# A change to a kernel

A Trainium2 kernel in raw Bass. Each change is traced through the code before it is run; then its result is given, and at the end why.

## The inputs

From the reference program:

~~~python
D_MODEL = 1024
BATCH = 1
SEQ = 512
DEPTH = 1
CHUNK = 64
SUB_CHUNK = 16
HG_DK = 128
HG_HEADS = D_MODEL // HG_DK
HG_DV = D_MODEL // HG_HEADS
HG_FD = HG_HEADS * HG_DK
HG_DI = HG_HEADS * HG_DV
LB_TAIL_LOGIT = 2.0
GM_BLOCK = 128
GM_WIDTH = D_MODEL
GM_GROUPS = 8
GM_CG = GM_WIDTH // GM_GROUPS
D_FF = -(-8 * D_MODEL // (3 * 256)) * 256
IN_WIDTH = 2 * HG_FD + 2 * HG_DI + 2 * GM_WIDTH + 2 * D_MODEL
IN_SPLITS = (HG_FD, 2 * HG_FD, 2 * HG_FD + HG_DI, 2 * HG_FD + 2 * HG_DI,
             2 * HG_FD + 2 * HG_DI + GM_WIDTH, 2 * HG_FD + 2 * HG_DI + 2 * GM_WIDTH,
             2 * HG_FD + 2 * HG_DI + 2 * GM_WIDTH + D_MODEL)
DEEPNORM_ALPHA = (2.0 * DEPTH) ** 0.25
DEEPNORM_BETA = (8.0 * DEPTH) ** -0.25
LN_EPS = 1e-5
RMS_EPS = 1e-6
_first_inputs = first_inputs
_narrow_inputs = first_inputs
DEPTH_2 = 2
HEAD_DIM = 64
ATTN_Q_HEADS = 8
ATTN_KV_HEADS = 2
ATTN_GROUP = ATTN_Q_HEADS // ATTN_KV_HEADS
ATTN_WIDTH = ATTN_Q_HEADS * HEAD_DIM
WINDOW = 128
def setup_inputs(seed=0):
    out = dict(first_inputs(seed))
    for name, value in second_inputs(seed + 1).items():
        if name != "x":
            out[name + "_2"] = value
    return out
def setup_inputs(seed=0):
    import zlib
    import numpy as np
    out = dict(_drawn_inputs(seed))
    spreads = {}
    factors = {'norm1_g_2': 5.833,
     'attn_q_norm_g_2': 200.0,
     'attn_k_norm_g_2': 200.0,
     'attn_sinks_2': 64.0,
     'rwkv_w2_2': 64.0,
     'rwkv_a0_2': 8.0,
     'rwkv_k_k_2': 200.0,
     'rwkv_k_a_2': 8.0,
     'rwkv_lnx_g_2': 200.0,
     'rwkv_lnx_b_2': 200.0,
     'norm2_g_2': 29.341}
    for name, (base, spread) in spreads.items():
        noise = np.random.default_rng([zlib.crc32(name.encode()), seed]).standard_normal(out[name].shape)
        drawn = base * np.exp(spread * noise) if base else spread * noise
        out[name] = jnp.asarray(drawn.astype(out[name].dtype))
    for name, factor in factors.items():
        out[name] = (out[name] * factor).astype(out[name].dtype)
    return out
~~~

## The kernel

This version passes the check below. Parts that the changes do not touch are left out, as marked.

~~~python
from contextlib import ExitStack
import numpy as np
import concourse.bass as bass
from concourse import mybir
F32, F32R = mybir.dt.float32, mybir.dt.float32r
ALU, ACT, AX = mybir.AluOpType, mybir.ActivationFunctionType, mybir.AxisListType
P = 128
T = 512
D = 1024
DT = D // P
FF = 2816
FT = FF // P
LAYERS = 2
HEADS = 8
CHUNK = 64
NCH = T // CHUNK
SUB = 16
BLK = 128
NBLK = T // BLK
PAIRS = 4
ALPHA = 2.0 ** 0.25
RWKV_DECAY = float(np.exp(np.float32(-0.5)))
KB = 256
FILLS_1 = 32 + 16 + 4 * 8 + 8 + 44 + 24
FILLS_L = 16 + 32 + 4 + 12 + 4 + 4 + 8 + 44 + 24
LEAD = 4
FILLS = FILLS_1 + LAYERS * FILLS_L + LEAD
SQ_KB, ACC_KB = 88, 90
# ... lines 29 to 35 stand in the diff
FILL_AT = [k for k, x in enumerate(ORDER) if x == "F"]
ADA_AT = [k for k, x in enumerate(ORDER) if x == "A"]
ADA_FIRST = 16
ADA_LATER = 32
CHUNKS_1 = 32 + 16 + 4 * 8 + 8 + 44 + 8
CHUNKS_L = 16 + 32 + 8 + 12 + 8 + 8 + 8 + 44 + 8
def columns(sizes):
    at, out = 0, {}
    for name, n in sizes:
        out[name] = at
        at += n
    return out, at
CONST, N_CONST = columns([("ident", 128), ("ones", 128), ("blk1", 128), ("chunk_start", T), ("upper", 64), ("incl", 64),
                          ("lower0", 64), ("level", 6 * 64), ("eye64", 64), ("band", 256),
                          ("dup", 256), ("cd", 4), ("eps", 4)])
TABLE, N_TABLE = columns([("cos", T), ("sin", T), ("dmat", 8 * 128), ("xi", 4 * 128), ("zeta", 4 * 128), ("rot", 128)])
PAR1, N_PAR1 = columns([("c", 8), ("b_ada", 48), ("lb0", 8), ("lb1", 8), ("hg_w", 1), ("gm_w", 8), ("gm_b", 8),
                        ("b_gate", 16), ("ln1_w", 8), ("ln1_b", 8), ("ln2_w", 8), ("ln2_b", 8)])
PAR2, N_PAR2 = columns([("norm1", 8), ("norm2", 8), ("qg", 1), ("kg", 1), ("sinks", 8), ("mu", 14), ("w0", 4), ("a0", 4),
                        ("k_k", 4), ("k_a", 4), ("r_k", 4), ("ln_g", 4), ("ln_b", 4)])
MASKED = -1.0e30
HG = {"ks": 76, "state": 84, "val_t": 88, "kdec_t": 90, "qs": 32, "qi": 34, "kdec": 38, "o": 40, "rstd": 42, "k": 92, "lf": 96,
      "cum": 98, "e1": 100, "st": 104.5, "rows": 106.5}
COND_KB = 108.5
GATE_A_KB = (92, 94, 96, 100, 102, 98, 76, 78)
V_SUM_KB = 98
RP = {"rn": 0, "kk": 8, "kb": 10, "cs": 98, "ei": 84, "ex": 86, "e": 92, "rk": 94}
RC = {"rb0": 0, "rb1": 2, "kr0": 4, "kr1": 8, "n": 40, "m": 42, "q": 44, "u0": 46, "u1": 48, "us": 50, "w": 51,
      "b_t": 92, "k_t": 94, "v_t": 96, "state": 98, "el": 100}
SLOTS = 13
STEP_AT = {1: ("w", 0), 3: ("u", 0), 5: ("y", 0), 7: ("w", 1), 9: ("u", 1), 11: ("y", 1)}
AT = {"rs": 32, "vt": 34, "kd": 36, "kn": 12, "sc": 40, "q": 60, "qs": 104.5}
RQ, RK, RV, RG = 68, 76, 84, 52
RT_H = {"qr": 0, "kr": 2, "qx": 4, "kz": 6, "t1": 8, "t2": 10, "rs": 12, "kz_t": 14}
# ... lines 70 to 83 left out
SCAN = [3] * (SLOTS * NCH // 2) + [3, 3, 3, 3, 2, 2]
# ... lines 85 to 88 left out
def build(nc, dram, out, scratch):
    ctx = ExitStack()
    with ctx:
# ... lines 92 to 94 left out
        def sem(name):
            if name not in sems:
                sems[name] = ctx.enter_context(nc.semaphore(name))
            return sems[name]
# ... lines 99 to 114 left out
        arena = sb("arena", int(ARENA_KB * KB))
# ... lines 116 to 119 left out
        def A(kb, n=T, at=0):
            lo = int(kb * KB)
            if isinstance(at, int):
                return arena[:, lo + at:lo + at + n]
            return arena[:, bass.ds(lo + at, n)]
        def tile(t, n, at):
            return t[:, at:at + n] if isinstance(at, int) else t[:, bass.ds(at, n)]
        def C(name, n, at=0):
            return tile(con, n, CONST[name] + at)
# ... lines 129 to 132 left out
        def P2(l, name, at=0, n=1):
            return tile(par2, n, l * N_PAR2 + PAR2[name] + at)
        def bank(b, n=512, at=0):
            return psum[:, 512 * b + at:512 * b + at + n]
        def region(table):
            return lambda name, n, at=0: A(table[name], n, at)
        hg, rp, rc, at = (region(table) for table in (HG, RP, RC, AT))
# ... lines 140 to 150 left out
        def chunks(ap, c=CHUNK):
            return ap.rearrange("p (a c) -> p a c", c=c)
# ... lines 153 to 159 left out
        fill_done = sem("fill_done")
# ... lines 161 to 167 left out
        def _(sp):
# ... lines 169 to 200 left out
            for l in range(LAYERS):
                f0 = l * FILLS_L + FILLS_1
                entries(first, f0, ADA_LATER)
                for n, e in enumerate(Z_ORDER):
# ... lines 205 to 239 left out
        def _(pe):
# ... lines 241 to 396 left out
            def hgrn_head(h):
# ... lines 398 to 407 left out
                for cc in range(NCH // 2):
                    for s in range(4):
                        for c in (2 * cc, 2 * cc + 1):
                            ins = mm(bank(6, SUB, 64 * cc + SUB * s)[64 * (c % 2):64 * (c % 2) + 64],
                                     hg("ks", 64, (4 * c + s) * 64), hg("qs", SUB, c * CHUNK + s * SUB), start=True, stop=True)
# ... lines 413 to 415 left out
                for c in range(NCH - 1):
# ... lines 417 to 470 left out
            squares_sum(3)
            idle_products(9)
            first_two(88, 22, 0, lambda k: pe.wait_ge(sem("ln_x"), DT + k + 1))
            next_two(88, 22, 0)
            gemm(92, 23, 40)
            gemm2816(132, 33, FT)
            residual_sum(4)
            idle_products(5)
            squares_sum(4)
            idle_products(11)
            for l in range(LAYERS):
                f0, c0 = l * FILLS_L + FILLS_1, l * (CHUNKS_L // 4) + CHUNKS_1 // 4
                gemm_rms(f0, c0, 0, 24 * l, 2 * l, l)
                def z_fill(q):
                    j = q % 4
                    pe.wait_ge(lo_ready, f0 + q + 1)
                    pe.wait_ge(chunk_out[j], c0 + q // 4 + l * SKEW[j])
                    for k in range(DT):
                        ins = blocks(j, XH, XL, bank(j), [k], [k], k == 0, k == DT - 1)
                        if q == 15 and k < DT - 1:
                            ins.then_inc(half_done, 1)
                    ins.then_inc(fill_done, 1)
                def lora(of, rows, x, out):
                    for n in range(4):
                        if out:
                            pe.wait_ge(sem("rw_lev"), 12 * l + 4 * out - 4 + n + 1)
                        mm(bank(4 + n), A(88, 128, of + 128 * n)[rows], A(x)[rows], start=True, stop=True).then_inc(sem("rw_lora"), 1)
                for q in range(4, 16):
                    z_fill(q)
                    if q == 5:
                        pe.wait_ge(sem("rw_act"), 2 * l + 1)
                        pe.wait_ge(sem("lora_in"), 16 * l + 16)
                        lora(0, slice(0, 64), 40, 0)
                    elif q == 7:
# ... lines 505 to 511 stand in the diff
                        ins.then_inc(sem("rp_ss"), 1)
                emitted = [0]
                def fill(n):
                    for _ in range(n):
                        k, part = divmod(emitted[0], 8)
                        b, late = MID_BANK[k], k >= MID_FIRST
                        if part == 0:
                            pe.wait_ge(lo_ready, f0 + (20 if late else 16) + k + 1)
                            pe.wait_ge(chunk_out[b], c0 + l * SKEW[b] + (14 + (k - MID_FIRST) // 2 if late else 4 + k // 4))
                        if k == 0:
                            pe.wait_ge(sem("rms_x"), 24 * l + 8 + part + 1)
                        ins = blocks(k % 4, XH, XL, bank(b), [part], [part], part == 0, part == 7)
                        if part == 7:
                            ins.then_inc(fill_done, 1)
                        emitted[0] += 1
                fill(PREP[0])
                for p in range(PAIRS):
                    pe.wait_ge(sem("rp_rk"), 4 * l + p + 1)
                    mm(bank(4 + p), C("blk1", 128), rp("rk", T, p % 2 * T), start=True, stop=True).then_inc(sem("rp_bn"), 1)
                    fill(PREP[1 + p])
                def by_head(b, at, left, right, n=64, first=True, last=True):
                    for h in range(2):
                        r = slice(64 * h, 64 * h + 64)
                        ins = mm(bank(b, n, at)[r], left[r], right[r], start=first, stop=last)
                    return ins
                def a_of(c, p, n=64):
                    return A(60, n, 2 * T * p + c * 128)
                def r_of(c, p):
                    return A(60, 64, 2 * T * p + 64 + c * 128)
                def b_of(c, p):
                    return A(76, 64, T * p + 64 * c)
                def k_of(c, p):
                    return A(24, 64, T * p + 64 * c)
                def cell(name, e, p, n=64):
                    return rc(name, n, n * (PAIRS * e + p))
                two = [(e, p) for e in range(2) for p in range(PAIRS)]
                def product(b, left, right):
                    for e, p in two:
                        ins = by_head(b, 64 * (PAIRS * e + p), cell(left, e, p), cell(right, e, p))
                    return ins
                def invert(m, slot):
                    u = f"u{m % 2}"
                    if slot == 0:
                        if m:
                            pe.wait_ge(sem("ri_td"), l * 4 + m)
                        for e, p in two:
                            ins = by_head(6 + e, 128 * p, b_of(2 * m + e, p), a_of(2 * m + e, p, 128), 128)
                        ins.then_inc(sem("ri_s"), 1)
                    elif slot == 1:
                        pe.wait_ge(sem("ri_sd"), l * 4 + m + 1)
                        for e, p in two:
                            ins = by_head(6, 64 * (PAIRS * e + p), a_of(2 * m + e, p), b_of(2 * m + e, p))
                        ins.then_inc(sem("ri_n"), 1)
                    if slot in (1, 2):
                        e = slot - 1
                        if e:
                            pe.wait_ge(sem("ri_kd"), l * 8 + 2 * m + 1)
# ... lines 569 to 578 left out
                    elif slot in (3, 5, 7, 9, 11):
# ... lines 580 to 586 left out
                    elif slot == 12:
                        pe.wait_ge(sem("ri_ud"), l * 20 + 5 * m + 5)
                        if m:
                            pe.wait_ge(sem("rs_yd"), l * NCH + 2 * m)
# ... lines 591 to 594 left out
                def step(c, what):
                    m, e = divmod(c, 2)
                    n = l * NCH + c + 1
                    own, other = 4 + e, 5 - e
                    kr, rb, u = f"kr{m % 2}", f"rb{m % 2}", f"u{m % 2}"
                    at = lambda name, p: rc(name, 64, 64 * p)
                    if what == "w":
                        pe.wait_ge(sem("ri_td"), l * 4 + m + 1)
                        pe.wait_ge(sem("rs_st"), l * NCH + c + 1)
                        for p in range(PAIRS):
                            by_head(own, 64 * p, a_of(c, p), at("state", p), last=False)
                            ins = by_head(own, 64 * p, rc(kr, 64, 128 * (PAIRS * e + p)), cell("v_t", e, p), first=False)
                        ins.then_inc(sem("rs_w"), 1)
                    elif what == "u":
# ... lines 609 to 612 left out
                    else:
                        pe.wait_ge(sem("rs_ud"), n)
                        for p in range(PAIRS):
                            by_head(own, 64 * p, at("state", p), r_of(c, p), last=False)
                            by_head(own, 64 * p, at("us", p), cell(rb, e, p), first=False, last=False)
                            ins = by_head(own, 64 * p, cell("v_t", e, p), rc(kr, 64, 128 * (PAIRS * e + p) + 64), first=False)
                        ins.then_inc(sem("rs_y"), 1)
                        if c == NCH - 1:
# ... lines 621 to 627 left out
                pe.wait_ge(sem("rp_done"), l * PAIRS + PAIRS)
                for m in range(NCH // 2):
# ... lines 630 to 635 left out
                k = SLOTS * NCH // 2
                for c in (NCH - 2, NCH - 1):
# ... lines 638 to 641 left out
                pe.wait_ge(sem("rs_yd"), (l + 1) * NCH)
                for h in range(2):
                    for p in (2 * h, 2 * h + 1):
                        ins = mm(bank(4 + p), C("blk1", 128), A(84, T, p * T), start=True, stop=True)
                    ins.then_inc(sem("ro_m"), 1)
                fill(RO[0])
                for h in range(2):
                    pe.wait_ge(sem("ro_s"), 2 * l + h + 1)
                    for p in (2 * h, 2 * h + 1):
                        ins = mm(bank(4 + p), C("blk1", 128), A(44, T, p * T), start=True, stop=True)
# ... lines 652 to 655 left out
                mm(bank(4), C("blk1", 128), at("rs", T), start=True, stop=True).then_inc(sem("at_ss"), 1)
                transposes(5, lambda k: A(14, 128, 128 * k)).then_inc(sem("av_tr"), 1)
                fill(RO[2])
                def query_squares(p):
                    pe.wait_ge(sem("at_sq"), 5 * l + p + 2)
                    mm(bank(7), C("blk1", 128), at("rs", T), start=True, stop=True).then_inc(sem("at_ss"), 1)
# ... lines 662 to 679 left out
                def attend(p):
# ... lines 681 to 737 left out
                    mm(bank(2), C("blk1", 128), rt("kz_t", T), start=True, stop=True).then_inc(sem("rt_var"), 1)
# ... lines 739 to 749 left out
        def _(act):
# ... lines 751 to 786 left out
            def rms_hi(l, name, t):
                fn(XH[:, t * T:(t + 1) * T], H[:, t * T:(t + 1) * T], ACT.Identity, scale=P2(l, name, t)).then_inc(sem("rms_hi"), 1)
# ... lines 789 to 800 left out
            def ln_rstd(n, kb):
                act.wait_ge(sem("ln_var"), n + 1)
                rstd("ln", 5, 1.0 / D, 0, A(kb), "ln_rstd")
# ... lines 804 to 855 left out
            def take_hgrn(i, j, done):
                kb, func = ((0, ACT.Silu), (16, ACT.Silu), (44, ACT.Sigmoid), (60, ACT.Copy))[j]
                fn(A(kb, T, i * T), bank(j), func).then_inc(done, 1)
# ... lines 859 to 864 left out
            def exponentials(h):
# ... lines 866 to 870 left out
                ks = hg("ks", 2048).rearrange("p (c i s) -> p c i s", c=NCH, i=4)
# ... lines 872 to 893 left out
            def gelu(i):
                nc.scalar.drain()
                for kb in (60, 16):
                    fn(A(kb, 2 * T, 2 * i * T), A(kb, 2 * T, 2 * i * T), ACT.Gelu).then_inc(sem("gm_gelu"), 1)
# ... lines 898 to 1013 left out
                    rms_hi(0, "norm1", t)
            for q in range(4):
                fn(A(16, 2 * T, 2 * q * T), H[:, 2 * q * T:(2 * q + 2) * T], ACT.Square).then_inc(sem("ln_sq"), 1)
            for l in range(LAYERS):
                f0, c0 = l * FILLS_L + FILLS_1, l * (CHUNKS_L // 4) + CHUNKS_1 // 4
                ln_exp_tables()
                hi(f0, 0)
                rms_rstd(2 * l)
                act.dma_start(A(88, 1024), dram["lora"][bass.ds(l, 1)].rearrange("a p n -> (a p) n")).then_inc(sem("lora_in"), 16)
                act.preload_act_table(ACT.Sigmoid)
                for j in range(1, 4):
                    hi(f0, j)
                z_hi = lambda q: hi(f0 + q // 4 * 4, q % 4)
                act.wait_ge(sem("rw_mix"), 14 * l + 2)
                fn(A(40)[0:64], A(40)[0:64], ACT.Tanh)
                fn(A(42), A(42), ACT.Sigmoid).then_inc(sem("rw_act"), 1)
                def lora_out(kb, first, func, name=None):
                    for n in range(4):
                        act.wait_ge(sem("rw_lora"), 12 * l + first + n + 1)
                        bias = {"bias": P2(l, name, n)} if name else {}
                        fn(A(kb, T, n * T), bank(4 + n), func, **bias).then_inc(sem("rw_lev"), 1)
                def decays(p):
                    act.wait_ge(sem("rp_cs"), l * PAIRS + p + 1)
                    fn(rp("e", T), rp("cs", T), ACT.Exp, scale=-RWKV_DECAY)
                    fn(rp("ei", T), rp("cs", T), ACT.Exp, scale=RWKV_DECAY)
                    fn(rp("ex", T), rp("ex", T), ACT.Exp, scale=-RWKV_DECAY).then_inc(sem("rp_e"), 1)
                z_hi(4)
                z_hi(5)
                lora_out(76, 0, ACT.Sigmoid, "w0")
                z_hi(6)
                z_hi(7)
                lora_out(44, 4, ACT.Sigmoid, "a0")
                z_hi(8)
                z_hi(9)
# ... lines 1048 to 1065 stand in the diff
                    if t < DT - 1:
                        act.wait_ge(half_done, 19 * l + t + 1)
                    else:
                        act.wait_ge(fill_done, f0 + 16)
                    fn(XH[:, t * T:(t + 1) * T], A(U_KB[t]), ACT.Copy).then_inc(sem("rms_hi"), 1)
                z_hi(15)
                emitted, taken = [0], [0]
                def take(k):
                    f, b = f0 + (20 if k >= MID_FIRST else 16) + k, MID_BANK[k]
                    buffer = A(92, T, 7 * T) if k == MID - 1 else spill_buffer(k)
                    act.wait_ge(fill_done, f + 1)
                    if 3 < k < MID - 1:
                        act.wait_ge(spilled[k % 4], spill_done(l, k - 4))
                    fn(buffer, bank(b), ACT.Sigmoid if GATE_B <= k < GATE_A else ACT.Copy).then_inc(chunk_out[b], 1)
                    hi(f - k % 4, k % 4)
                    if k == MID - 1:
                        return
                    late = k >= MID_FIRST
                    act.wait_ge(chunk_out[b], c0 + l * SKEW[b] + (15 + (k - MID_FIRST) // 2 if late else 5 + k // 4))
                    act.dma_start(scratch[k], buffer).then_inc(spilled[k % 4], 16)
                def takes(n):
                    emitted[0] += n
                    while 8 * (taken[0] + 1) <= emitted[0]:
                        take(taken[0])
                        taken[0] += 1
                takes(PREP[0])
                for p in range(1, PAIRS):
                    decays(p)
                    takes(PREP[p])
                act.preload_act_table(ACT.Sigmoid)
                def step(c, what):
                    n = l * NCH + c + 1
                    own = 4 + c % 2
                    if what == "w":
                        act.wait_ge(sem("rs_w"), n)
                        fn(rc("w", 256), bank(own, 256), ACT.Copy).then_inc(sem("rs_wd"), 1)
                    elif what == "u":
                        act.wait_ge(sem("rs_u"), n)
                        fn(rc("us", 256), bank(own, 256, 256), ACT.Copy).then_inc(sem("rs_ud"), 1)
                    else:
                        act.wait_ge(sem("rs_y"), n)
                        fn(A(84, 4 * T).rearrange("p (a t) -> p a t", a=PAIRS)[:, :, c * CHUNK:c * CHUNK + CHUNK],
                           chunks(bank(own, 256)), ACT.Copy).then_inc(sem("rs_yd"), 1)
                for m in range(NCH // 2):
                    for slot in range(SLOTS):
# ... lines 1111 to 1113 left out
                        if slot == SLOTS - 1:
                            act.wait_ge(sem("ri_t"), l * 4 + m + 1)
                            fn(rc("b_t", T), bank(6), ACT.Copy)
                            fn(rc("k_t", T), bank(7), ACT.Copy)
                            fn(rc("v_t", T), bank(5), ACT.Copy).then_inc(sem("ri_td"), 1)
                        k = SLOTS * m + slot
                        takes(SCAN[k - 1] if k else PREP[-1])
                k = SLOTS * NCH // 2
                for c in (NCH - 2, NCH - 1):
# ... lines 1123 to 1132 left out
                act.wait_ge(sem("rs_y"), l * NCH + NCH)
# ... lines 1134 to 1137 left out
                two_pairs = lambda kb, h: A(kb, 2 * T, 2 * h * T)
# ... lines 1139 to 1184 left out
                def attend(p):
# ... lines 1186 to 1190 left out
                    for hh in range(2):
# ... lines 1192 to 1197 left out
                        fn(small[:, s + 12:s + 16], small[:, s:s + 4], ACT.Exp, bias=P2(l, "sinks", 2 * p + hh)).then_inc(sem("at_p"), 1)
# ... lines 1199 to 1227 left out
                gate = lambda kb, q: fn(A(kb, 2 * T, 2 * q * T), A(kb, 2 * T, 2 * q * T), ACT.Sigmoid).then_inc(sem("gate_s"), 1)
# ... lines 1229 to 1249 left out
        def _(dve):
            tt, ts, stt, cp = nc.vector.tensor_tensor, nc.vector.tensor_scalar, nc.vector.scalar_tensor_tensor, nc.vector.tensor_copy
            def drain():
                nc.vector.drain()
# ... lines 1254 to 1258 left out
            def centred(n, mean):
                dve.wait_ge(sem("ln_sum"), mean)
                for q in range(4):
                    stt(chunks(A(0, 2 * T, 2 * q * T), T), bc(bank(4), 2), -1.0 / D, chunks(Ht(2 * q, 2), T), ALU.mult, ALU.add)\
# ... lines 1263 to 1277 left out
            def residual(f, step, gate, weighted=False):
                for t in range(DT):
                    h = Ht(t, 1)
                    dve.wait_ge(fill_done, f + step * (t + 1))
                    ins = stt(h, bank(t % 4), mod[:, gate + t:gate + t + 1], h, ALU.mult, ALU.add)
# ... lines 1283 to 1288 left out
                    if t == DT - 1:
                        cp(small[:, 48:49], small[:, 48:49]).then_inc(sem("acc"), 1)
                    if weighted:
                        w = lbt[:, 8 + t:9 + t]
                        if t == 0:
                            ins = ts(A(WSUM_KB), h, w, None, ALU.mult)
                        else:
                            ins = stt(A(WSUM_KB), h, w, A(WSUM_KB), ALU.mult, ALU.add)
                        if t == DT - 1:
                            ins.then_inc(sem("acc"), 1)
            def rms_lo(l, name, n0, t):
                dve.wait_ge(sem("rms_hi"), n0 + t + 1)
                s = slice(t * T, (t + 1) * T)
                stt(XL[:, s], Ht(t, 1), P2(l, name, t), XH[:, s].bitcast(F32), ALU.mult, ALU.subtract).then_inc(sem("rms_x"), 1)
# ... lines 1303 to 1348 left out
            ts(lbs[:, 8:16], lbs[:, 0:8], -1.0, 1.0, ALU.mult, ALU.add)
            drain()
            ts(lbt[:, 0:8], lbs[:, 8:16], -1.0, None, ALU.mult)
# ... lines 1352 to 1354 left out
            cp(A(COND_KB, 256).rearrange("p (k c) -> p k c", c=32)[:, :, 0], cond[:]).then_inc(sem("cond"), 1)
            ts(lbt[:, 8:16], P1("ln1_w", 0, 8), 1.0 / D, None, ALU.mult)
# ... lines 1357 to 1359 left out
            ts(lbt[:, 24:25], lbt[:, 24:25], -1.0 / D / D, None, ALU.mult)
            ts(lbt[:, 25:26], lbt[:, 25:26], 1.0 / D, None, ALU.mult)
            drain()
            ts(lbt[:, 16:24], P1("ln1_b", 0, 8), lbt[:, 25:26], None, ALU.subtract)
            centred(0, 1)
            dve.wait_ge(sem("ln_rstd"), 1)
            for q in range(4):
                x = chunks(A(0, 2 * T, 2 * q * T), T)
                tt(x, x, bc(A(RSTD_KB), 2), ALU.mult)
            for k in range(4):
# ... lines 1370 to 1374 left out
                ts(mod[:, 4 * k:4 * k + 4], mod[:, 4 * k:4 * k + 4], 1.0, None, ALU.add)
                drain()
                t0 = 4 * (k - 2)
                for t in range(t0, t0 + 4):
                    ts(A(16, T, t * T), A(0, T, t * T), mod[:, 8 + t:9 + t], mod[:, t:t + 1], ALU.mult, ALU.add).then_inc(sem("ln_u"), 1)
# ... lines 1380 to 1382 left out
            ts(H[:], H[:], ALPHA, None, ALU.mult)
# ... lines 1384 to 1386 left out
            def ks_part(s):
                return hg("ks", 2048).rearrange("p (c i s) -> p c i s", c=NCH, i=4)[:, :, s, :SUB * (s + 1)]
            def sums(h):
                dve.wait_ge(sem("hg_lf"), h + 1)
                nc.vector.tensor_tensor_scan(hg("cum", T), C("chunk_start", T), hg("lf", T), 0.0, ALU.mult, ALU.add)
                drain()
                tt(hg("lf", T), hg("cum", T), hg("lf", T), ALU.subtract)
                drain()
            def exponents(h):
                ref = chunks(hg("lf", T), SUB)[:, :, 0]
                tt(chunks(hg("qs", T), SUB), chunks(hg("cum", T), SUB), each(ref, SUB), ALU.subtract)
                last = chunks(hg("cum", T))[:, :, CHUNK - 1]
                tt(chunks(hg("kdec", T)), each(last, CHUNK), chunks(hg("cum", T)), ALU.subtract).then_inc(sem("hg_ex"), 1)
                for s in range(4):
                    n = SUB * (s + 1)
                    ins = tt(ks_part(s), each(chunks(hg("lf", T))[:, :, SUB * s], n), chunks(hg("cum", T))[:, :, :n], ALU.subtract)
                ins.then_inc(sem("hg_ex"), 1)
            def operands(h):
                buf = h % 2 * T
                q, k = A(0, T, h * T), hg("k", T, buf)
                dve.wait_ge(sem("hg_exp"), 2 * h + 1)
                tt(hg("qs", T), hg("qs", T), q, ALU.mult)
                tt(hg("kdec", T), hg("kdec", T), k, ALU.mult)
                tt(hg("qi", T, buf), hg("e1", T, buf), q, ALU.mult).then_inc(sem("hg_q"), 1)
                dve.wait_ge(sem("hg_exp"), 2 * h + 2)
                for s in range(4):
                    ins = tt(ks_part(s), ks_part(s), chunks(k)[:, :, :SUB * (s + 1)], ALU.mult)
                ins.then_inc(sem("hg_q"), 1)
# ... lines 1415 to 1420 left out
            def hgrn_head(h):
                buf = h % 2 * T
                if h < HEADS - 1:
                    sums(h + 1)
# ... lines 1425 to 1429 left out
                for p0 in (0, 64):
                    r = slice(p0, p0 + 64)
                    ins = tt(chunks(hg("st", T), 128)[r, :, p0:p0 + 64], chunks(bank(6, 256))[r], bc(C("incl", 64)[r], 4), ALU.mult)
# ... lines 1433 to 1438 left out
                for c in range(NCH - 1):
                    e = hg("e1", T, buf)[:, c * CHUNK + CHUNK - 1:c * CHUNK + CHUNK]
                    ins = stt(hg("state", 128, 128 * c + 128), hg("state", 128, 128 * c), e, bank(4 if c % 2 else 7, 128, 128 * (c // 2)), ALU.mult, ALU.add)
                    if c < NCH - 2:
                        drain()
                ins.then_inc(sem("hg_s"), 1)
                if h < HEADS - 1:
                    operands(h + 1)
# ... lines 1447 to 1455 left out
                stt(hg("o", T), bank(5), P1("hg_w"), A(16, T, h * T), ALU.mult, ALU.mult).then_inc(sem("hg_og"), 1)
            dve.wait_ge(sem("const_in"), 80)
            sums(0)
# ... lines 1459 to 1461 left out
            operands(0)
# ... lines 1463 to 1474 left out
            for q in range(4):
                xc = chunks(A(60, 2 * T, 2 * q * T), T)
                stt(xc, bc(bank(4), 2), -1.0 / D, xc, ALU.mult, ALU.add).then_inc(sem("ln_xc"), 1)
# ... lines 1478 to 1480 left out
            ts(mod[:, 32:40], mod[:, 32:40], 1.0, None, ALU.add)
            dve.wait_ge(sem("const_in"), 112)
            nc.vector.memset(chunks(A(32, 1024), 128)[64:128, :, 0:64], 0.0).then_inc(sem("gm_mask"), 1)
# ... lines 1484 to 1497 left out
            for g in range(8):
                dve.wait_ge(sem("gm_sv"), g + 1)
                tt(chunks(A(40), 128), chunks(bank(5 + 2 * (g % 2)), 128), bc(A(36, 128, g * 128), 4), ALU.add)
# ... lines 1501 to 1530 left out
            cp(mean, bank(6))
            drain()
            stt(mean, bank(4), lbt[:, 24:25], mean, ALU.mult, ALU.add)
            drain()
            for t in range(DT):
                stt(A(Q_KB, T, t * T), A(0, T, t * T), P1("ln1_w", t), mean, ALU.mult, ALU.subtract)
            drain()
            dve.wait_ge(sem("ln_rstd"), 3)
            for q in range(4):
                x = chunks(A(Q_KB, 2 * T, 2 * q * T), T)
                tt(x, x, bc(r0, 2), ALU.mult).then_inc(sem("ln_xc"), 1)
            tt(mean, mean, r0, ALU.mult)
            dve.wait_ge(sem("ln_rstd"), 4)
            for t in range(DT):
                stt(A(0, T, t * T), A(Q_KB, T, t * T), lbt[:, 16 + t:17 + t], r1, ALU.add, ALU.mult).then_inc(sem("ln_u"), 1)
                if t:
                    low(DT, t - 1)
            low(DT, DT - 1)
            for t in range(DT):
                stt(Ht(t, 1), A(Q_KB, T, t * T), P1("ln1_b", t), mean, ALU.add, ALU.add)
            drain()
            ts(H[:], H[:], ALPHA, None, ALU.mult)
            ffn(88, 22, 0)
            residual(132, 3, 40)
            centred(4, 5)
            dve.wait_ge(sem("ln_rstd"), 5)
            for q in range(4):
                x = chunks(A(0, 2 * T, 2 * q * T), T)
                tt(x, x, bc(A(RSTD_KB), 2), ALU.mult).then_inc(sem("ln_u"), 1)
            for t in range(DT):
                rms_lo(0, "norm1", 0, t)
            for h in range(2):
                dve.wait_ge(sem("ln_sq"), 20 + 2 * h + 2)
                tt(A(16 + 8 * h, 2 * T), A(16 + 8 * h, 2 * T), A(20 + 8 * h, 2 * T), ALU.add)
            drain()
            tt(A(16, 2 * T), A(16, 2 * T), A(24, 2 * T), ALU.add)
            drain()
            tt(A(ACC_KB), A(16), A(16, T, T), ALU.add).then_inc(sem("acc"), 1)
            for l in range(LAYERS):
                f0, c0 = l * FILLS_L + FILLS_1, l * (CHUNKS_L // 4) + CHUNKS_1 // 4
                def take(q, j, f):
                    dve.wait_ge(fill_done, f)
                    tt(A(12, T, Z_ORDER[q] * T), bank(j), A(R_KB), ALU.mult).then_inc(chunk_out[j], 1)
# ... lines 1574 to 1580 stand in the diff
                    drain()
                    stt(z, d, P2(l, "mu", t), z, ALU.mult, ALU.add).then_inc(sem("rw_mix"), 1)
# ... lines 1583 to 1590 stand in the diff
                    nc.vector.tensor_tensor_scan(rp("cs", T), C("chunk_start", T), SG, 0.0, ALU.mult, ALU.add)
                    drain()
                    tt(rp("ex", T), rp("cs", T), SG, ALU.subtract).then_inc(sem("rp_cs"), 1)
                for q in range(4, 12):
                    take(q, q % 4, f0 + q + 1)
                    normed(q - 4)
# ... lines 1597 to 1645 stand in the diff
                    return chunks(bank(b), 128)
                def invert(m, slot):
                    u, rb, kr = f"u{m % 2}", f"rb{m % 2}", f"kr{m % 2}"
                    if slot == 0:
                        dve.wait_ge(sem("ri_s"), l * 4 + m + 1)
                        for e in range(2):
                            tt(chunks(rc(u, 256, 256 * e)), half(6 + e)[:, :, 0:64], bc(C("level", 64), PAIRS), ALU.mult)
                            ins = tt(chunks(rc(rb, 256, 256 * e)), half(6 + e)[:, :, 64:128], bc(C("incl", 64), PAIRS), ALU.mult)
                        ins.then_inc(sem("ri_sd"), 1)
                        drain()
                        tt(chunks(rc(u, 512)), chunks(rc(u, 512)), bc(C("eye64", 64), 2 * PAIRS), ALU.add)
                    elif slot == 1:
                        dve.wait_ge(sem("ri_n"), l * 4 + m + 1)
                        tt(chunks(rc("m", 512)), chunks(bank(6)), bc(C("lower0", 64), 2 * PAIRS), ALU.mult)
                        cp(rc("n", 512), bank(6))
                        drain()
                        tt(chunks(rc("m", 512)), chunks(rc("m", 512)), bc(C("eye64", 64), 2 * PAIRS), ALU.add).then_inc(sem("ri_nd"), 1)
                    if slot in (1, 2):
                        e = slot - 1
                        dve.wait_ge(sem("ri_k"), l * 8 + 2 * m + e + 1)
                        tt(chunks(rc(kr, 512, 512 * e), 128), half(7), bc(C("upper", 128), PAIRS), ALU.mult).then_inc(sem("ri_kd"), 1)
                    if slot in (2, 4, 6, 8, 10):
                        v = slot // 2
                        dve.wait_ge(sem("ri_q"), l * 20 + 5 * m + v)
                        tt(chunks(rc("q", 512)), chunks(bank(6)), bc(C("level", 64, 64 * v), 2 * PAIRS), ALU.mult).then_inc(sem("ri_qd"), 1)
                    elif slot in (3, 5, 7, 9, 11):
                        v = slot // 2
                        if v < 5:
                            dve.wait_ge(sem("ri_u"), l * 20 + 5 * m + v)
                            tt(rc("m", 512), rc("m", 512), bank(7), ALU.add).then_inc(sem("ri_md"), 1)
                        else:
                            dve.wait_ge(sem("ri_u"), l * 20 + 5 * m + v)
                        tt(rc(u, 512), rc(u, 512), bank(6), ALU.add).then_inc(sem("ri_ud"), 1)
                def step(c):
                    dve.wait_ge(sem("rs_n"), l * (NCH - 1) + c + 1)
                    tt(rc("state", 256), rc("state", 256), bank(5 - c % 2, 256), ALU.add)
                    drain()
                    el = chunks(rc("el", 32), 8)[:, :, c:c + 1].broadcast_to([P, PAIRS, 64])
                    tt(chunks(rc("state", 256)), chunks(rc("state", 256)), el, ALU.mult).then_inc(sem("rs_st"), 1)
                for m in range(NCH // 2):
# ... lines 1686 to 1691 left out
                step(NCH - 2)
                two_pairs = lambda kb, h: A(kb, 2 * T, 2 * h * T)
                for h in range(2):
                    dve.wait_ge(sem("ro_m"), 2 * l + h + 1)
                    stt(two_pairs(92, h), bank(4 + 2 * h, 2 * T), -1.0 / 64, two_pairs(84, h), ALU.mult, ALU.add).then_inc(sem("ro_c"), 1)
                for h in range(2):
                    y = two_pairs(92, h)
                    dve.wait_ge(sem("ro_r"), 2 * l + h + 1)
                    for p in (2 * h, 2 * h + 1):
                        stt(A(92, T, p * T), A(92, T, p * T), P2(l, "ln_g", p), A(24, T, p * T), ALU.mult, ALU.mult)
                    drain()
                    for p in (2 * h, 2 * h + 1):
                        stt(A(92, T, p * T), A(92, T, p * T), P2(l, "ln_b", p), A(16, T, p * T), ALU.add, ALU.add)
# ... lines 1705 to 1711 left out
                stt(at("kn", T), A(12), P2(l, "kg"), at("rs", T), ALU.mult, ALU.mult).then_inc(sem("ak_n"), 1)
# ... lines 1713 to 1731 left out
                def operands(p):
                    n = l * PAIRS + p
                    q, k = A(RQ, T, p * T), A(RK, T, p * T)
                    dve.wait_ge(sem("at_rs"), 5 * l + p + 2)
                    stt(at("qs", T), at("q", T, p * T), P2(l, "qg"), at("rs", T), ALU.mult, ALU.mult).then_inc(sem("at_q"), 1)
                    drain()
                    dve.wait_ge(sem("rt_rot"), n + 1)
                    tt(rt("t1", T), bank(5), TB("sin", T), ALU.mult)
                    stt(rt("t2", T), bank(6), 0.125, TB("sin", T), ALU.mult, ALU.mult).then_inc(sem("rt_t"), 1)
                    tt(rt("qr", T), q, TB("cos", T), ALU.mult)
                    stt(rt("kr", T), k, 0.125, TB("cos", T), ALU.mult, ALU.mult)
                    drain()
                    tt(rt("qr", T), rt("qr", T), rt("t1", T), ALU.add)
                    tt(rt("kr", T), rt("kr", T), rt("t2", T), ALU.add)
                    drain()
                    tt(chunks(rt("kz", T), 128), chunks(rt("kr", T), 128), bc(TB("zeta", 128, 128 * p), 4), ALU.mult)
                    if p:
                        dve.wait_ge(sem("rt_o"), n)
                    tt(chunks(rt("qx", T), 128), chunks(rt("qr", T), 128), bc(TB("xi", 128, 128 * p), 4), ALU.mult).then_inc(sem("rt_qk"), 1)
                def attend(p):
                    n = l * PAIRS + p
                    dve.wait_ge(sem("at_sc"), n + 1)
                    for hh in range(2):
                        s, sc = 24 * hh, lambda w, a=0: at("sc", w, 1024 * hh + a)
                        nc.vector.memset(sc(128), MASKED)
                        stt(sc(128, 128), bank(4 + 2 * hh, 128, 128), 0.125, C("band", 128, 128), ALU.mult, ALU.add)
                        stt(chunks(sc(768, 256), 256), chunks(bank(4 + 2 * hh, 768, 256), 256), 0.125, bc(C("band", 256), 3), ALU.mult, ALU.add)
                        drain()
                        nc.vector.reduce_max(small[:, s + 4:s + 8], chunks(sc(1024), 256), AX.X)
                        drain()
                        ts(small[:, s:s + 4], small[:, s + 4:s + 8], P2(l, "sinks", 2 * p + hh), -1.0, ALU.max, ALU.mult).then_inc(sem("at_m"), 1)
                    dve.wait_ge(sem("rt_sc"), n + 1)
                    for hh in range(2):
                        ins = tt(chunks(rt("st", T, T * hh), 128), chunks(bank(2 + hh), 128), bc(TB("dmat", 128, 128 * (2 * p + hh)), 4), ALU.mult)
                    ins.then_inc(sem("rt_st"), 1)
                    for hh in range(2):
# ... lines 1768 to 1773 left out
                        pb = chunks(at("sc", 1024, 1024 * hh), 256)
                        tt(pb, pb, each(small[:, s + 20:s + 24], 256), ALU.mult).then_inc(sem("at_pn"), 1)
                    dve.wait_ge(sem("rt_kv"), n + 1)
                    tt(chunks(rt("t1", 384), 128), chunks(bank(2, 384), 128), bc(C("blk1", 128), 3), ALU.mult)
                    drain()
                    for b in range(NBLK - 1):
                        ins = stt(rt("state", 128, 128 * b + 128), rt("state", 128, 128 * b), C("cd", 1, p), rt("t1", 128, 128 * b), ALU.mult, ALU.add)
# ... lines 1781 to 1789 left out
                operands(0)
                for p in range(PAIRS):
                    attend(p)
                    if p < PAIRS - 1:
                        operands(p + 1)
# ... lines 1795 to 1816 left out
def shape_constants():
# ... lines 1818 to 1824 left out
    put("blk1", (r[:, None] // 64 == r[None, :] // 64))
    put("chunk_start", np.broadcast_to(np.arange(T)[None] % CHUNK != 0, (P, T)))
# ... lines 1827 to 1833 left out
    key = np.arange(2 * BLK)
    seen = (key[None] > r[:, None]) & (key[None] <= r[:, None] + BLK)
# ... lines 1836 to 1858 left out
def kernel(**inputs):
# ... lines 1860 to 1895 left out
    parts = {"F": list(fills[FILLS_HG:]), "A": list(ada)}
# ... lines 1897 to 1904 left out
    par2 = np.concatenate([np.concatenate(
        [columns_of(a["norm1_g_2"][l]), columns_of(a["norm2_g_2"][l]), twice(a["attn_q_norm_g_2"][l]), twice(a["attn_k_norm_g_2"][l]),
         np.broadcast_to(a["attn_sinks_2"][l][None], (P, HEADS)), columns_of(a["rwkv_shift_mu_2"][l])]
        + [columns_of(a[f"rwkv_{n}_2"][l].reshape(-1)) for n in ("w0", "a0", "k_k", "k_a", "r_k", "lnx_g", "lnx_b")], axis=1)
# ... lines 1909 to 1926 left out
~~~

## The check

Each version is built for the chip and then run in the instruction-level simulator with its race detector on. The run must end, and the outputs must be finite and agree with the reference within bounds. A version can fail by a data race, a semaphore race, a deadlock, NaN or inf, wrong values, a read of memory that it has not written, or a refusal by the build. The simulator fills memory that was never written with NaN and refuses most reads of bytes that still belong to an earlier tile.

## Change 1, to the kernel above

~~~diff
--- before.py
+++ after.py
@@ -29,7 +29,7 @@
 ROW_KB = 36
 Q_KB, WSUM_KB, MEAN_KB, RSTD_KB, RSTD2_KB = 36, 52, 54, 34, 56
 R_KB, U_KB = 94, (68, 70, 72, 74, 101, 103, 105, 107)
-Z_ORDER = [14, 15] + list(range(14))
+Z_ORDER = [14, 15, 6, 7, 8, 9, 2, 3, 4, 5, 0, 1, 10, 11, 12, 13]
 MIX_HI, MIX_LO = (16, 17, 18, 19, 20, 21, 0, 1), range(8, 16)
 FILLS_HG = 34
 ORDER = "FAAFAAFAAFAA"
@@ -505,7 +505,7 @@
                         lora(0, slice(64, 128), 40, 1)
                     elif q == 9:
                         lora(512, slice(0, 128), 42, 2)
-                    elif q == 13:
+                    elif q == 11:
                         pe.wait_ge(sem("rw_act"), 2 * l + 2)
                         for p in range(PAIRS):
                             ins = mm(bank(4 + p), C("blk1", 128), rp("rn", T, p * T), start=True, stop=True)
@@ -1048,18 +1048,18 @@
                 ln_exp_tables()
                 lora_out(52, 8, ACT.Copy)
                 z_hi(10)
-                decays(0)
-                z_hi(11)
-                act.wait_ge(sem("rw_mix"), 14 * l + 10)
+                act.wait_ge(sem("rw_mix"), 14 * l + 6)
                 for p in range(PAIRS):
                     ins = fn(rp("rn", T, p * T), A(24, T, p * T), ACT.Square, scale=P2(l, "k_k", p))
                 ins.then_inc(sem("rw_act"), 1)
-                z_hi(12)
-                z_hi(13)
+                decays(0)
+                z_hi(11)
                 act.wait_ge(sem("rp_mx"), l + 1)
                 fn(rp("rn", 4 * T), rp("rn", 4 * T), ACT.Ln)
                 nc.scalar.drain()
                 fn(rp("rn", 4 * T), rp("rn", 4 * T), ACT.Exp, scale=-0.5).then_inc(sem("rp_rn"), 1)
+                z_hi(12)
+                z_hi(13)
                 z_hi(14)
                 for t in range(DT):
                     act.wait_ge(sem("rms_u"), 8 * l + t + 1)
@@ -1574,7 +1574,9 @@
                 def normed(t):
                     stt(A(U_KB[t]), Ht(t, 1), P2(l, "norm1", t), A(R_KB), ALU.mult, ALU.mult).then_inc(sem("rms_u"), 1)
                 def shift(t, j):
-                    z, d = A(16, T, t * T), A(60, T, j * T)
+                    if t < 0:
+                        return
+                    z, d = A(16, T, t * T), A(64, T, j % 2 * T)
                     drain()
                     tt(d[:, 1:T], z[:, 0:T - 1], z[:, 1:T], ALU.subtract)
                     ts(d[:, 0:1], z[:, 0:1], -1.0, None, ALU.mult)
@@ -1583,8 +1585,7 @@
                 dve.wait_ge(sem("rms_rstd"), 2 * l + 1)
                 for q in range(4):
                     take(q, q, f0 + q + 1)
-                    if q < 2:
-                        shift(Z_ORDER[q] - 2, q)
+                    shift(Z_ORDER[q] - 2, q)
                 def sums(p):
                     SG = A(76, T, p * T)
                     dve.wait_ge(sem("rw_lev"), 12 * l + p + 1)
@@ -1597,49 +1598,55 @@
                     shift(Z_ORDER[q] - 2, q % 4)
                     if q == 9:
                         sums(0)
+                def bonus(p):
+                    dve.wait_ge(sem("rp_bn"), l * PAIRS + p + 1)
+                    tt(A(16, T, p * T), bank(4 + p), A(32, T, p * T), ALU.mult).then_inc(sem("rp_done"), 1)
+                def key(p):
+                    K, AA = A(24, T, p * T), A(44, T, p * T)
+                    dve.wait_ge(sem("rw_lev"), 12 * l + 4 + p + 1)
+                    ts(rp("kb", T), AA, -1.0, P2(l, "k_a", p), ALU.add, ALU.mult)
+                    drain()
+                    stt(rp("kb", T), rp("kb", T), 1.0, K, ALU.add, ALU.mult)
+                    drain()
+                    stt(rp("rk", T, p % 2 * T), A(16, T, p * T), P2(l, "r_k", p), rp("kb", T), ALU.mult, ALU.mult)\
+                        .then_inc(sem("rp_rk"), 1)
+                def operands(p):
+                    R, K = A(16, T, p * T), A(24, T, p * T)
+                    SG, AA = A(76, T, p * T), A(44, T, p * T)
+                    dve.wait_ge(sem("rp_rn"), l + 1)
+                    stt(rp("kk", T), K, P2(l, "k_k", p), rp("rn", T, p * T), ALU.mult, ALU.mult)
+                    drain()
+                    tt(AA, rp("kk", T), AA, ALU.mult)
+                    ar = A(60, 2 * T, p * 2 * T).rearrange("p (c k t) -> p c k t", c=NCH, k=2)
+                    dve.wait_ge(sem("rp_e"), l * PAIRS + p + 1)
+                    stt(ar[:, :, 0, :], chunks(rp("kk", T)), -1.0, chunks(rp("ex", T)), ALU.mult, ALU.mult)
+                    tt(ar[:, :, 1, :], chunks(R), chunks(rp("e", T)), ALU.mult)
+                    cp(rc("el", 8, 8 * p), chunks(rp("e", T))[:, :, CHUNK - 1])
+                    drain()
+                    tt(SG, AA, rp("ei", T), ALU.mult)
+                    tt(K, rp("kb", T), rp("ei", T), ALU.mult)
+                    drain()
+                dve.wait_ge(sem("rp_ss"), l + 1)
+                ts(rp("rn", 4 * T), bank(4, 4 * T), 1e-24, None, ALU.max).then_inc(sem("rp_mx"), 1)
                 for q in range(12, 15):
                     take(q, q % 4, f0 + q + 1)
                     shift(Z_ORDER[q] - 2, q % 4)
-                dve.wait_ge(sem("rp_ss"), l + 1)
-                ts(rp("rn", 4 * T), bank(4, 4 * T), 1e-24, None, ALU.max).then_inc(sem("rp_mx"), 1)
+                    if q == 12:
+                        key(0)
+                    elif q == 13:
+                        operands(0)
                 for t in range(DT):
                     dve.wait_ge(sem("rms_hi"), 24 * l + 8 + t + 1)
                     s = slice(t * T, (t + 1) * T)
                     lo(XL[:, s], A(U_KB[t]), XH[:, s]).then_inc(sem("rms_x"), 1)
                 take(15, 3, f0 + 16)
                 shift(Z_ORDER[15] - 2, 3)
-                def bonus(p):
-                    dve.wait_ge(sem("rp_bn"), l * PAIRS + p + 1)
-                    tt(A(16, T, p * T), bank(4 + p), A(32, T, p * T), ALU.mult).then_inc(sem("rp_done"), 1)
                 drain()
-                for p in range(PAIRS):
-                    n = l * PAIRS + p + 1
-                    R, K = A(16, T, p * T), A(24, T, p * T)
-                    SG, AA = A(76, T, p * T), A(44, T, p * T)
-                    rk = rp("rk", T, p % 2 * T)
-                    if p:
-                        sums(p)
-                    dve.wait_ge(sem("rw_lev"), 12 * l + 4 + p + 1)
-                    ts(rp("kb", T), AA, -1.0, P2(l, "k_a", p), ALU.add, ALU.mult)
-                    drain()
-                    stt(rp("kb", T), rp("kb", T), 1.0, K, ALU.add, ALU.mult)
-                    drain()
-                    stt(rk, R, P2(l, "r_k", p), rp("kb", T), ALU.mult, ALU.mult).then_inc(sem("rp_rk"), 1)
-                    dve.wait_ge(sem("rp_rn"), l + 1)
-                    stt(rp("kk", T), K, P2(l, "k_k", p), rp("rn", T, p * T), ALU.mult, ALU.mult)
-                    drain()
-                    tt(AA, rp("kk", T), AA, ALU.mult)
-                    ar = A(60, 2 * T, p * 2 * T).rearrange("p (c k t) -> p c k t", c=NCH, k=2)
-                    dve.wait_ge(sem("rp_e"), n)
-                    stt(ar[:, :, 0, :], chunks(rp("kk", T)), -1.0, chunks(rp("ex", T)), ALU.mult, ALU.mult)
-                    tt(ar[:, :, 1, :], chunks(R), chunks(rp("e", T)), ALU.mult)
-                    cp(rc("el", 8, 8 * p), chunks(rp("e", T))[:, :, CHUNK - 1])
-                    drain()
-                    tt(SG, AA, rp("ei", T), ALU.mult)
-                    tt(K, rp("kb", T), rp("ei", T), ALU.mult)
-                    drain()
-                    if p:
-                        bonus(p - 1)
+                for p in range(1, PAIRS):
+                    sums(p)
+                    key(p)
+                    operands(p)
+                    bonus(p - 1)
                 bonus(PAIRS - 1)
                 nc.vector.memset(rc("state", 256), 0.0).then_inc(sem("rs_st"), 1)
                 def half(b):
~~~

### Trace

**Step 1. Hunks in order.**
- `Z_ORDER` becomes `[14, 15, 6, 7, 8, 9, 2, 3, 4, 5, 0, 1, 10, 11, 12, 13]`. This alters the destination of the `take`s for q = 2 to 11 and the order of shifts.
- PE: the `rn` sum of squares moves from after `z_fill(13)` to after `z_fill(11)`. It touches banks 4 to 7, `rw_act` and `rp_ss`.
- ACT: the squares wait for `rw_mix` 14l+6 instead of 14l+10. `decays(0)` and `z_hi(11)` follow them, and `z_hi(12)` and `z_hi(13)` follow the Ln/Exp pair.
- DVE `shift`: returns for t < 0, and `d` moves from `A(60, T, j * T)` to `A(64, T, j % 2 * T)`.
- DVE: all of q = 0..3 now shift.
- DVE: `key` and `operands` are split out of the pair loop. The `ALU.max` moves ahead of q = 12. `key(0)` runs after q = 12 and `operands(0)` after q = 13, and the pair loop starts at 1.

**Step 2. Does the new order cover every tile, and do the waits count the right ones?**
`take` writes `A(12, T, Z_ORDER[q] * T)`, and the shift index is Z_ORDER[q] - 2.
- q = 0, 1: t = 12, 13 (40, 42 KB)
- q = 2..5: t = 4..7 (24 to 30 KB)
- q = 6..9: t = 0..3 (16 to 22 KB)
- q = 10, 11: t = -2, -1, skipped
- q = 12..15: t = 8..11 (32 to 38 KB)

That makes 14 `rw_mix` increments, as before. The first two are the lora inputs, matching ACT's 14l+2. The first six add all four key tiles, which are what the Square reads at `A(24, T, p * T)`. The value 14l+6 is right.

**Step 3. Do PE, ACT and DVE deadlock around the moved products?**
- ACT emits `z_hi(10)`, waits for mix 6 (q = 5 on DVE), posts `rw_act`, runs `decays(0)`, then `z_hi(11)`.
- `decays(0)` needs `rp_cs` from `sums(0)`, run at q = 9, whose fill has its high half from the earlier `z_hi(5)`.
- PE runs `z_fill(11)`, whose high half precedes ACT's wait on `rp_mx`, and then the `rn` products.
- DVE finishes q = 11, waits for `rp_ss`, and posts `rp_mx`. Only then does ACT go on to `z_hi(12)`.

No cycle appears in the printed waits. The body of `hi` and the producer of `lo_ready` are left out.

**Step 4. Are banks 4 to 7 free for the products at q = 11?**
Their previous use is `lora(512, ..., 2)` at q = 9. ACT reads it in `lora_out(52, 8, ACT.Copy)`, before the Squares whose last increment is `rw_act`, and PE waits for `rw_act` 2l+2. The ACT queue is strict FIFO by the Trainium skill's PSUM page, so the increment follows those reads. The `ALU.max` then reads banks 4 to 7 after `rp_ss`.

**Step 5. Do the moved `d` buffers collide with `operands(0)`?**
`operands(0)` writes `ar = A(60, 2 * T, 0)`, which is 60 to 64 KB. Later shifts use q = 14 → 64 KB and q = 15 with j = 3 → 66 KB. They are disjoint. Two shifts apart, one `d` is reused: q = 12 and q = 14 both use 64, with the `drain()` that opens shift 13 between. `ar` for p = 1 covers 64 to 68 KB, but it comes after the last shift and a `drain()`. U tiles at 68 to 74 stay clear.

**Step 6. What else does the early `key(0)` write?**
It writes `rp("kb", T)` at 10 KB and `rp("rk", T, p % 2 * T)`. With `RP = {... "rk": 94}` and p = 0, the second is `A(94, 512, 0)`, 94 to 96 KB. The top of the file has `R_KB, U_KB = 94, (...)`. So `rk` of pair 0 and the reciprocal-RMS row occupy the same 2 KB.

Who still reads that row? `take` is `tt(A(12, T, Z_ORDER[q] * T), bank(j), A(R_KB), ALU.mult)`. Before the change every `take` through `take(15, 3, f0 + 16)` preceded the pair loop. Now the DVE order is:
- `take(12)`, reading the true row; `shift(8)`
- `key(0)`: `ts` kb, drain, `stt` kb, drain, `stt(rp("rk", T, 0), ...)` into 94 KB
- `take(13)`: wait `fill_done` f0+14, then `tt` reading 94 KB

`take(13)`, `take(14)` and `take(15)` then read r·r_k·kb instead of the reciprocal RMS. These give Z tiles 11, 12 and 13, which are value tiles t = 9, 10 and 11 at 34, 36 and 38 KB. Nothing printed rewrites the row between, and neither `RP` nor `R_KB` is changed by the diff.

**Step 7. Is the read in `take(13)` even ordered behind the write?**
`key(0)` ends with the `rk` write and `.then_inc(sem("rp_rk"), 1)`, without a drain. The next DVE instructions are the wait on `fill_done` and the `tt`. That wait counts PE's z fills; PE waits for `rp_rk` only after q = 15 and `fill(PREP[0])`, so it carries no order from the `rk` write. The Trainium skill's Vector page says that same-engine read-after-write without a semaphore or an intervening op can read stale data. The kernel itself puts `drain()` between such pairs, as between the two `kb` writes. So the write and the read of 94 KB are an unordered overlapping pair. The values are wrong too if the read sees the new bytes.

**Step 8. Remaining places.**
- `operands(0)` writes `kk` at 8 KB, AA at 44, SG at 76, K at 24 and `el` at 100. ACT's read of K for the Squares is finished once `rp_rn` arrives.
- `e` at 92 KB ends at 94, clear of R.
- `key(2)` reuses 94 KB after `bonus(0)`, which waits for `rp_bn`, so PE has read `rk` 0.
- `kb` is rewritten by `key(1)` after the drain that ends `operands(0)`.
- `bonus(0)` reads V at 32 KB after the last drain.

These close.

**Step 9. Weighing.**
The fault is the overlay of `rk` on the live `R_KB` row. It is met first at `take(13)` in layer 0, in every schedule, as an undrained read after a write on DVE, which the race detector should report during the run. If same-engine pairs go unreported, three value tiles would be scaled by the wrong row and the output comparison would fail with finite values. No deadlock is expected earlier. The forecast is a data race, with wrong values as the second choice.

Verdict before the run: it fails with a data race (chance of passing: 4 in 100).

### Result

The version failed with a data race.

~~~text
RaceCondition: Single-core race (core 0)
READ(arena) without proper synchronization with prior op WRITE(arena) which is DVE instruction #550, but this READ is only synchronized with DVE instructions through #549.
Prior Instruction I-17601 : DVE TensorScalarPtr out=[dt.float32@arena_set+24064:[[28032, 128], [1, 512]]] in=[dt.float32@arena_set+4096:[[28032, 128], [1, 512]], dt.float32@par2_set+56:[[136, 128], [1, 1]], dt.float32@arena_set+2560:[[28032, 128], [1, 512]]] op0=AluOpType.mult reverse0=False op1=AluOpType.mult reverse1=False apply_transpose=False is_tensor_scalar_addr=False is_scalar_tensor_tensor=True is_tensor_tensor_scan=False negate_second_output=False  update:S[rp_rk]++1
Current Instruction I-17603 : DVE TensorTensor wait:S[fill_done]>=170 out=[dt.float32@arena_set+8704:[[28032, 128], [1, 512]]] in=[dt.float32@psum_set+512:[[4096, 128], [1, 512]], dt.float32@arena_set+24064:[[28032, 128], [1, 512]]] op=AluOpType.mult  update:S[chunk_out1]++1
~~~

## Trying a fix

Step 6 found this fault. The prior write, I-17601, starts at element 24064, which is 94 KB: `rk` of pair 0, with `kb` at 2560 as input. I-17603 is `take(13)`, reading that row as `A(R_KB)` and writing 8704. The repair tried here holds the `rk` write until `take(15)` has read the row.

~~~diff
--- before.py
+++ after.py
@@ -1609,4 +1609,5 @@
                     stt(rp("kb", T), rp("kb", T), 1.0, K, ALU.add, ALU.mult)
                     drain()
+                def bonus_in(p):
                     stt(rp("rk", T, p % 2 * T), A(16, T, p * T), P2(l, "r_k", p), rp("kb", T), ALU.mult, ALU.mult)\
                         .then_inc(sem("rp_rk"), 1)
@@ -1643,7 +1644,9 @@
                 shift(Z_ORDER[15] - 2, 3)
                 drain()
+                bonus_in(0)
                 for p in range(1, PAIRS):
                     sums(p)
                     key(p)
+                    bonus_in(p)
                     operands(p)
                     bonus(p - 1)
~~~

The `rk` write of pair 0 now follows `take(15)`, the last shift and a drain. Its inputs survive: `operands(0)` changes neither 16 KB nor `kb` at 10 KB, and `key(1)` comes later. `rp_rk` still rises four times per layer, and PE waits for it only after `z_fill(15)`. The remaining risk is a second overlay behind the early `operands(0)` or the early Squares, in left-out lines or in layer 1; the printed ranges show none. Chance of passing: 77 in 100.

The patched version passed the check.

The run confirms that the deferred `rk` write of pair 0 and the other moved work pass together; it was not run on a chip. This cures the fault: the three late takes again read the reciprocal RMS. It gives up only the early place of one `stt`; the early `key(0)` arithmetic, `operands(0)` and the new tile order stay. No other printed place needs mending.

## Why change 1 failed

A read right after a write on the same engine can be stale, as the Trainium skill's Vector page states; a semaphore removes that, and this kernel uses `drain()`. Apart from that order, two names for the same columns can be live only in turn. In the first kernel the pair loop ran after `take(15, 3, f0 + 16)` and a `drain()`, so the row was dead by then.

A chip is harmed (not run): even with order, the takes for q = 13 to 15 would multiply by `rk` instead of the reciprocal RMS; a drain alone would leave that.

The trace in hindsight. Step 6 decided it by placing `rk` of pair 0 on the live `R_KB` row; step 7 then showed that the wait on f0+14 carries no order from the `rk` write. Both hold. The tile numbers 11, 12, 13 and the addresses 34, 36, 38 KB recount correctly. The result settles the doubt in step 9 for this same-engine pair on DVE: it is reported. Step 3 rested partly on the left-out body of `hi` and the `lo_ready` producer; the failing run stops before it can settle the later waits, but the patched version clears them in both layers. The wrong values named as second choice are removed by the same repair.

To carry over. When a block is hoisted above the last uses of a scratch row, compute the address of each buffer that it writes and check it against rows known by another name, here `R_KB` and `"rk"`, that later instructions still read.
